# A change to a kernel

A Trainium2 kernel in raw Bass. Each change is traced through the code before it is run; then its result is given, and at the end why.

## The inputs

From the reference program:

~~~python
D_MODEL = 1024
BATCH = 1
SEQ = 512
DEPTH = 2
CHUNK = 64
Q_BLOCK = 128
EPS = 1e-6
NEG_INF = -1e30
MLA_HEADS = 8
QK_NOPE = 64
QK_ROPE = 32
V_HEAD = 64
Q_LORA = 256
KV_LORA = 128
ROPE_THETA = 10000.0
MLA_WIDTH = MLA_HEADS * V_HEAD
POOL_WINDOWS = (2, 4, 8, 16)
POOL_GROUPS = 4
POOL_GROUP_DIM = 64
POOL_WIDTH = POOL_GROUPS * POOL_GROUP_DIM
POOL_MAX_WIN = 16
SGU_BLOCK = 128
SGU_GROUPS = 4
SGU_GROUP_DIM = 64
SGU_WIDTH = SGU_GROUPS * SGU_GROUP_DIM
CONV_K = 3
CONV_WIDTH = 256
N_BRANCH = 4
D_FF = ((8 * D_MODEL + 3 * 256 - 1) // (3 * 256)) * 256
IN_SIZES = (Q_LORA, KV_LORA, QK_ROPE, POOL_WIDTH, SGU_WIDTH, SGU_WIDTH,
            CONV_WIDTH, CONV_WIDTH, CONV_WIDTH, N_BRANCH * D_MODEL)
IN_WIDTH = sum(IN_SIZES)
DEPTH_2 = 1
GRID_W = 64
CTX_LEN = 256
NA_HEADS = 8
NA_HEAD_DIM = 64
NA_WIN_ROWS = 8
NA_WIN_COLS = 16
GLA_HEADS = 4
GLA_DK = 64
GLA_DV = 128
GLA_GATE_RANK = 16
GLA_GATE_TAU = 16.0
GLA_LOG_ALPHA_MIN = -1.0
GLA_CHUNK = 64
N_MOD = 6
def setup_inputs(seed=0):
    out = dict(first_inputs(seed))
    for name, value in second_inputs(seed + 1).items():
        if name != "x":
            out[name + "_2"] = value
    return out
def setup_inputs(seed=0):
    import zlib
    import numpy as np
    out = dict(_drawn_inputs(seed))
    spreads = {}
    factors = {'g_cq': 7.263,
     'g_ckv': 4.575,
     'ctx_2': 5.787,
     'c_ctx_2': 3.493,
     'b_mod_2': 6.276,
     'norm1_g_2': 8.0,
     'norm2_g_2': 8.0,
     'na_q_norm_g_2': 8.0,
     'na_k_norm_g_2': 8.0,
     'na_rpb_2': 8.0,
     'gla_w_alpha_2': 6.223,
     'gla_b_alpha_2': 4.224,
     'gla_norm_g_2': 8.0,
     'w_branch_na_2': 2.981}
    for name, (base, spread) in spreads.items():
        noise = np.random.default_rng([zlib.crc32(name.encode()), seed]).standard_normal(out[name].shape)
        drawn = base * np.exp(spread * noise) if base else spread * noise
        out[name] = __import__('jax').numpy.asarray(drawn.astype(out[name].dtype))
    for name, factor in factors.items():
        out[name] = (out[name] * factor).astype(out[name].dtype)
    return out
~~~

## The kernel

This version passes the check below. Parts that the changes do not touch are left out, as marked.

~~~python
import numpy as np
import concourse.bass as bass
from concourse import mybir
from contextlib import ExitStack
F32 = mybir.dt.float32
F32R = mybir.dt.float32r
ALU = mybir.AluOpType
ACT = mybir.ActivationFunctionType
AXX = mybir.AxisListType.X
P, S, D, KT, TT = 128, 512, 1024, 8, 4
DEPTH, HEADS, FT, CTX = 2, 8, 22, 256
EPS = 1e-6
SCALE_MLA = (64 + 32) ** -0.5
BL = 140
B_CQ, B_KR, B_PIN, B_SU, B_SV, B_CVC, B_CVX, B_CVB = 0, (3, 5), (4, 6), 7, 9, 11, 13, 16
B_UQN, B_UQR, B_UKV, B_HEAD, B_BRA, B_OUT, B_FFN, B_DOWN = 15, 18, 19, 20, 52, 64, 72, 116
# ... lines 17 to 19 left out
USES = [("early", tuple(EARLY_BANK.count(b) for b in range(8))), ("head", (16, 16, 16, 4, 0, 0, 0, 0)),
        ("bra", (4, 4, 4, 4, 0, 0, 0, 0)), ("out", (2, 2, 2, 2, 0, 0, 0, 0)), ("ffn", (11, 11, 11, 11, 0, 0, 0, 0)),
        ("down", (2, 2, 2, 2, 0, 0, 0, 0))]
FIRST_USE, _t = {}, [0] * 8
for _name, _n in USES:
    FIRST_USE[_name] = tuple(_t)
    _t = [a + b for a, b in zip(_t, _n)]
# ... lines 27 to 33 stand in the diff
B2_NA, B2_BRA, B2_OUT, B2_FFN = B2 + N_EARLY, B2 + N_EARLY + 12, B2 + N_EARLY + 24, B2 + N_EARLY + 32
EARLY_2 = [(n, None) for n in ("lr_c", "kgc0", "zc0", "zc1", "zc2", "zc3")]
EARLY_2 += [("lr", 0), ("kg0", 1)] + [(n, None) for n in ("z0", "z1", "z2", "z3", "ks0")]
EARLY_2 += [("kg1", 2), ("kgc1", 2), ("ks1", None)]
EARLY_2 += [(f"vg{j}", 6) for j in range(6)]
# ... lines 39 to 47 left out
IN_TILES = [[(f"att{2 * p + h}_{d}", None) for d in range(2) for h in range(2)] for p in range(2)]
# ... lines 49 to 81 left out
C_IDENT, C_ONES, C_ROPE, C_INV, C_WIN, C_EPS, C_MASKQ, C_MASKK, N_CONST = 0, 128, 256, 768, 800, 802, 803, 931, 1059
class Count:
    def __init__(self, sem):
        self.sem, self.base, self.n, self.outer = sem, 0, 0, []
# ... lines 86 to 97 left out
def build(nc, io):
    NB = io["weights"].shape[0]
    ctx = ExitStack()
    with ctx:
# ... lines 102 to 110 left out
        resid = keep("resid", [P, KT, S])
        act_hi_at, act_lo_at = top[0], top[0] + KT * S * 4
        act_hi, act_lo = keep("act_hi", [P, KT, S], F32R), keep("act_lo", [P, KT, S], F32R)
        w_raw = keep("w_raw", [P, 2, 1024])
        w_hi, w_lo = keep("w_hi", [P, 2, 1024], F32R), keep("w_lo", [P, 2, 1024], F32R)
        tmp = keep("tmp", [P, 4, S])
        params_at = top[0]
        params = keep("params", [P, N_PARAM])
        const = keep("const", [P, N_CONST])
        spread = keep("spread", [P, 8, P])
        root, rroot = keep("root", [P, 8]), keep("rroot", [P, 8])
# ... lines 122 to 126 left out
        cs = keep("cs", [P, 2, 8])
        g_pre = keep("g_pre", [P, 8])
        pick = keep("pick", [P, 8])
# ... lines 130 to 154 left out
        early, _ = region(mix_end[0])
# ... lines 156 to 174 left out
        merge, _ = region(mrg_at)
        mrg_hi, mrg_lo = at("mrg_hi", [P, KT, S], phase + 16384, F32R), merge("mrg_lo", [P, KT, S], F32R)
        raw_hi, raw_lo = at("raw_hi", [P, KT, S], phase, F32R), at("raw_lo", [P, KT, S], phase + KT * S * 4, F32R)
# ... lines 178 to 181 left out
        mod_acc = at("mod_acc", [P, 32, P], act_lo_at)
        high, _ = region(rows_pos[0] + 2 * FT * S * 4)
# ... lines 184 to 188 left out
        y_root, y_rroot = spread[:, 0, :], spread[:, 1, :]
# ... lines 190 to 193 left out
        rstd_row, root_row = squares
# ... lines 195 to 216 left out
        bias = lay("bias", [P, 4, TT, 256], 40)
# ... lines 218 to 234 left out
        ident, ones = const[:, C_IDENT:C_IDENT + P], const[:, C_ONES:C_ONES + P]
        rope = const[:, C_ROPE:C_ROPE + S]
        inv16 = const[:, C_INV:C_INV + 32].rearrange("p (c t) -> p c t", c=2)
        eps = const[:, C_EPS:C_EPS + 1]
# ... lines 239 to 243 left out
        bank = [ctx.enter_context(nc.psum_tensor(f"bank{i}", [P, 512], F32)) for i in range(8)]
        square_acc = bank[5][:, :]
        def sem(name):
            return ctx.enter_context(nc.semaphore(name))
        const_loaded, params_loaded = sem("const_loaded"), sem("params_loaded")
        x_loaded = [sem(f"x_loaded{k}") for k in range(KT)]
        raw_loaded = [sem("raw_loaded0"), sem("raw_loaded1")]
        hi_split, blocks_split, blocks_done = sem("hi_split"), sem("blocks_split"), sem("blocks_done")
        bank_free = [sem(f"bank_free{b}") for b in range(8)]
        x_ready = sem("x_ready")
        y_sq, y_sum, root_done, spread_done, bc_done = (sem(n) for n in (
            "y_sq", "y_sum", "root_done", "spread_done", "bc_done"))
        x_sq, x_summed, x_root = sem("x_sq"), sem("x_summed"), sem("x_root")
# ... lines 257 to 263 stand in the diff
            k_rope_ready = (sem(n) for n in (
                "pooled_ready", "sv_root", "vn_ready", "conv_ready", "small_done", "sgu_ready", "br_hi_ready",
                "br_lo_ready", "q_rope_ready", "k_rope_ready"))
        staged, scored, negmax_ready, prob_ready, prob_turned, prob_t_ready, pv_done, acc_ready = (sem(n) for n in (
            "staged", "scored", "negmax_ready", "prob_ready", "prob_turned", "prob_t_ready", "pv_done", "acc_ready"))
# ... lines 269 to 274 left out
        cs_loaded, cs_ready, mod_used, mods_done, mod_ready = (sem(n) for n in (
            "cs_loaded", "cs_ready", "mod_used", "mods_done", "mod_ready"))
        mod_loaded = [sem(f"mod_loaded{j}") for j in range(4)]
        g_pre_loaded, ident_placed = sem("g_pre_loaded"), sem("ident_placed")
# ... lines 279 to 309 left out
        block = ctx.enter_context(nc.Block())
        @block.sync
        def _(sp):
            weights = io["weights"]
            mods = io["mods"]
# ... lines 315 to 324 stand in the diff
                    for j in range(4):
                        load(BL * l + B_DOWN + 4 * i + j, j % 2)
                        n = 24 * l + 4 * i + j
                        sp.wait_ge(mod_used, n + 3)
                        sp.dma_start(mod_raw[:, j % 2, :], mods[n]).then_inc(mod_loaded[j], 16)
            sp.dma_start(swap, io["swap"]).then_inc(swap_loaded, 16)
            with sp.Fori(B2 // 2, NB // 2) as i:
                for j in range(2):
                    load(2 * i + j, j)
            for b in range(NB // 2 * 2, NB):
                load(b, b % 2)
        @block.gpsimd
        def _(pool):
            def split(b, j):
                nc.gpsimd.tensor_tensor(w_hi[:, j, :], w_raw[:, j, :], one[:, 0:1].to_broadcast([P, 1024]), ALU.mult)\
                    .then_inc(hi_split, 1)
                pool.wait_ge(hi_split, b + 1)
                nc.gpsimd.tensor_tensor(w_lo[:, j, :], w_raw[:, j, :], w_hi[:, j, :].bitcast(F32),
# ... lines 343 to 352 stand in the diff
                        pool.wait_ge(raw_loaded[j], 16 * i + 16)
                        pool.wait_ge(blocks_done, 2 * i + j - 1)
                        split(2 * i + j, j)
            def add_scaled_rows(n):
                for k in range(KT):
                    pool.wait_ge(row_scaled, 8 * n + k + 1)
                    nc.gpsimd.tensor_tensor(resid[:, k, :], resid[:, k, :], tmp[:, k % 4, :], ALU.add)\
                        .then_inc(x_ready, 1)
# ... lines 361 to 366 left out
            for b in range(NB // 2 * 2, NB):
                pool.wait_ge(raw_loaded[b % 2], 16 * (b // 2 + 1))
                pool.wait_ge(blocks_done, b - 1)
                split(b, b % 2)
        @block.tensor
        def _(pe):
# ... lines 373 to 382 left out
            def take(b):
                pe.wait_ge(blocks_split, b + 3)
            def free(b, n):
                pe.wait_ge(bank_free[b], n + 1)
            def strip_sums(out, rows, start=True, stop=True):
                for g in range(TT):
                    last = mm(out[32 * g:32 * g + 32, :], ones[:, 0:32], rows[:, g * P:g * P + P], start=start, stop=stop)
                return last
            def strip_rows(out, strips):
                for g in range(TT):
                    last = mm(out[:, g * P:g * P + P], ident[:, 32 * g:32 * g + 1].to_broadcast([P, P]), strips,
                              start=True, stop=True)
                return last
# ... lines 396 to 398 left out
            def y_norm_last(n):
                pe.wait_ge(y_sq, 8 * n + 8)
                strip_sums(bank[7][:, 0:P], squares[1], start=False).then_inc(y_sum, 1)
# ... lines 402 to 404 left out
            def y_norm_spread(n):
                pe.wait_ge(spread_done, n + 1)
                strip_rows(bank[6], y_rroot).then_inc(bc_done, 1)
            def x_norm_sum(n, k):
                pe.wait_ge(x_sq, 8 * n + k + 1 - KT + len(SQUARED_BY_ACT))
                mm(bank[7][:, :], ones, squares[k % 2], start=(k == 0), stop=(k == KT - 1)).then_inc(x_summed, 1)
            def x_norm_added(n):
                pe.wait_ge(x_summed, 8 * n + KT - 1 + 2)
                strip_sums(bank[7][:, 0:P], sum_sq, stop=False)
            def x_norm_rest(n):
                pe.wait_ge(x_sq, 8 * n + len(SQUARED_BY_ACT))
                strip_sums(bank[7][:, 0:P], squares[(KT - 1) % 2], start=False).then_inc(x_summed, 1)
            def x_norm_total(n):
                pe.wait_ge(x_summed, 8 * n + KT - 1 + 2)
                mm(bank[7][:, :], ones, row_squares[:, KT - 2, :], start=True, stop=True).then_inc(x_summed, 1)
# ... lines 420 to 424 left out
            def high_parts(out, slot, tile, rows_hi, rows_lo, start):
                mm(out, w_hi[:, slot, tile * P:tile * P + P], rows_hi, start=start, stop=False)
                mm(out, w_hi[:, slot, tile * P:tile * P + P], rows_lo, start=False, stop=False)
            def low_part(out, slot, tile, rows_hi, stop):
                return mm(out, w_lo[:, slot, tile * P:tile * P + P], rows_hi, start=False, stop=stop)
            def block_product(b, out, slot, rows_hi, rows_lo, ks, start=True, stop=True, norm=None, each=None,
                              amid=None):
                pe.wait_ge(hi_split, b + 1)
                for t, k in enumerate(ks):
                    high_parts(out, slot, t, rows_hi[:, k, :], rows_lo[:, k, :], start and t == 0)
                    if each is not None:
                        each(k)
                if norm is not None:
                    y_norm_first(norm)
                if amid is not None:
                    amid()
                take(b)
                for t, k in enumerate(ks):
                    last = low_part(out, slot, t, rows_hi[:, k, :], stop and k == ks[-1])
# ... lines 444 to 460 stand in the diff
                    pe.wait_ge(hi_split, b + 1)
                    for k in range(KT):
                        mm(out, w_hi[:, slot, k * P:k * P + P], act_hi[:, k, :], start=(k == 0), stop=False)
                    for k in range(4):
                        mm(out, w_hi[:, slot, k * P:k * P + P], act_lo[:, k, :], start=False, stop=False)
                else:
                    for k in range(4, KT):
                        mm(out, w_hi[:, slot, k * P:k * P + P], act_lo[:, k, :], start=False, stop=False)
                    take(b)
                    for k in range(KT):
                        last = low_part(out, slot, k, act_hi[:, k, :], k == KT - 1)
                    last.then_inc(blocks_done, 1)
            def first_two(b, outs, lo0, slot, signal=True):
                take(b)
                take(b + 1)
# ... lines 476 to 491 left out
            def first_from_raw(b0, odd):
                for j in range(2):
                    b, slot, ks = b0 + j, (j + odd) % 2, range(KT - 1 if j == 0 else KT)
                    pe.wait_ge(hi_split, b + 1)
                    for k in ks:
                        pe.wait_ge(raw_lo_ready, 8 * DEPTH + k + 1)
                        high_parts(bank[j][:, :], slot, k, raw_hi[:, k, :], raw_lo[:, k, :], k == 0)
                        if j == 1 and k == 4:
                            pe.wait_ge(x_rroot, 1)
                            strip_rows(bank[7], y_rroot).then_inc(x_strips, 1)
# ... lines 502 to 505 left out
                    if j == 0:
                        x_norm_added(2 * DEPTH + 1)
                        x_norm_rest(2 * DEPTH + 1)
                        pe.wait_ge(raw_lo_ready, 8 * DEPTH + KT)
                        last = product(bank[j][:, :], slot, KT - 1, raw_hi[:, KT - 1, :], raw_lo[:, KT - 1, :], False, True)
                    last.then_inc(blocks_done, 1)
            def second_two(b0, lo0, odd):
                take(b0)
                for k in range(KT + 2):
# ... lines 515 to 519 left out
                    if k == 2:
                        pe.wait_ge(hi_split, b0 + 2)
# ... lines 522 to 576 left out
            def merging(l, b_bra, which, at, odd=0):
                at_hi, at_lo, _, _, _, _, heads_from = at
# ... lines 579 to 592 left out
            def w_out(l, b_out, which, at, odd=0, norm=None):
                _, _, _, _, m_hi, m_lo, _ = at
# ... lines 595 to 605 left out
            def take_bank(name):
                free(BANK_OF[name], USE_OF[name])
# ... lines 608 to 610 left out
            def mod_sums(half, b):
                for g in range(4):
                    last = mm(bank[b][32 * g:32 * g + 32, :], ones[:, 0:32],
                              mod_acc[:, 16 * half:16 * half + 16, 32 * g:32 * g + 32], start=True, stop=True)
                return last
            def context_sums(t):
                if t in (2, 4):
                    pe.wait_ge(ctx_squared, t // 2)
                    for j in range(4):
                        last = mm(bank[6][:, 0:CTX], ones, ctx_sq[:, j, :], start=(t == 2 and j == 0),
# ... lines 621 to 623 left out
                if k == 8:
                    pe.wait_ge(mod_used, 24 * (DEPTH - 1) + 16 + 4)
                    mod_sums(0, 5).then_inc(mods_first, 1)
            def context(out, slot, ks):
                for k in ks:
# ... lines 629 to 652 stand in the diff
                                  range(4 * half, 4 * half + 4), half == 0, half == 1)
                for u, b in ((4, B_PIN[0]), (5, B_PIN[1]), (6, B_SU), (7, B_SU + 1)):
                    if u < 6:
                        k_r(u - 4)
                    if u == 4 and l > 0:
                        pe.wait_ge(mod_ready, l)
                    if u == 6:
                        out = early_bank(u)
                        pe.wait_ge(hi_split, BL * l + b + 1)
# ... lines 662 to 664 left out
                        take(BL * l + b)
                        for k in range(KT):
                            last = low_part(out[:, :], b % 2, k, act_hi[:, k, :], k == KT - 1)
                        last.then_inc(blocks_done, 1)
                        pe.wait_ge(cq_sq, 3 * l + 3)
                    else:
                        full(BL * l + b, early_bank(u)[:, :], b % 2, (raw_hi, raw_lo) if u < 6 else (act_hi, act_lo))
                    if u == 6:
                        for k in range(2):
                            strip_sums(bank[7][:, 0:P], tmp[:, k, :], start=(k == 0), stop=(k == 1))
                        strip_sums(bank[7][:, P:2 * P], tmp[:, 2, :]).then_inc(cq_ss, 1)
                for half in range(2):
                    slot = (B_SV + half) % 2
                    pe.wait_ge(hi_split, BL * l + B_SV + half + 1)
# ... lines 679 to 1189 left out
        def _(act):
# ... lines 1191 to 1193 left out
            def rows_out(n, b0, per, then=None):
                run(root[:, 4:5], ones[:, 0:1], ACT.Sqrt)
                for t in range(KT):
# ... lines 1197 to 1199 left out
                    run(squares[m % 2], bank[m][:, :], ACT.Square).then_inc(y_sq, 1)
                    if t == KT - 1:
                        act.wait_ge(y_sum, 8 * n + 8 + 2)
                        run(y_root, bank[7][:, 0:P], ACT.Sqrt, bias=eps, scale=1.0 / D).then_inc(root_done, 1)
                    run(y[:, t, :], bank[m][:, :], ACT.Copy).then_inc(bank_free[m], 1)
                    if then is not None:
                        then(t)
            def context_norm(t):
                if t in (0, 2):
# ... lines 1209 to 1212 left out
                    run(ctx_sq[:, :, :], ctx_raw[:, 2 * t:2 * t + 4, :], ACT.Square).then_inc(ctx_squared, 1)
                if t == 4:
                    act.wait_ge(f_lo_ready, FT * DEPTH + 2)
                    act.wait_ge(ctx_ss, 2)
                    run(root_row_c, bank[6][:, 0:CTX], ACT.Sqrt, bias=eps, scale=1.0 / D).then_inc(ctx_root, 1)
                if t == 6:
                    act.wait_ge(blocks_done, BL * (DEPTH - 1) + B_DOWN + 3 * 7 + 1)
                    for k in range(KT):
                        act.wait_ge(ctx_t, k + 1)
                        run(hc_hi[:, k, :], ctx_raw[:, k, :], ACT.Identity, bias=mod(M_SHIFT1C, k)).then_inc(ctx_hi, 1)
            def x_squares(n, updated):
                for k in range(KT):
                    updated(k)
                    act.wait_ge(x_summed, 8 * n + k + 1)
                    run(squares[k % 2], resid[:, k, :], ACT.Square).then_inc(x_sq, 1)
            def x_norm(n):
                act.wait_ge(x_summed, 8 * n + 8 + 2)
                run(root_row, bank[7][:, :], ACT.Sqrt, bias=eps, scale=1.0 / D).then_inc(x_root, 1)
            def apply_hi(l):
                for k in range(KT):
                    act.wait_ge(t_ready, 8 * l + k + 1)
                    run(act_hi[:, k, :], bank[NORM_BANK[k % 2]][:, :], ACT.Copy).then_inc(hi_ready, 1)
            def ffn_one(b0, ordinal, f0, i, j):
                act.wait_ge(blocks_done, b0 + 4 * i + 2 * j + 1)
                run(tmp[:, j, :], bank[2 * j][:, :], ACT.Silu).then_inc(bank_free[2 * j], 1)
                act.wait_ge(bank_free[2 * j + 1], ordinal(2 * j + 1) + i + 2)
                run(f_hi[:, 2 * i + j, :], tmp[:, 2 + j, :], ACT.Copy).then_inc(f_hi_ready, 1)
            def ffn(b0, ordinal, f0):
                with act.Fori(1, FT // 2) as i:
                    for j in range(2):
                        ffn_one(b0, ordinal, f0, i, j)
            def ffn_scaled(b0, ordinal, f0):
                with act.Fori(0, FT // 2) as i:
                    for j in range(2):
                        act.wait_ge(bank_free[2 * j], ordinal(2 * j) + i + 2)
                        run(tmp[:, j, :], tmp[:, j, :], ACT.Silu).then_inc(silu_done, 1)
                        act.wait_ge(f_ready, f0 + 2 * i + j + 1)
                        run(f_hi[:, 2 * i + j, :], tmp[:, 2 + j, :], ACT.Copy).then_inc(f_hi_ready, 1)
            def merging(l, b_bra, which, at):
                at_hi, _, gates, _, m_hi, _, _ = at
                with act.Fori(0, 2) as i:
                    for pr in range(2):
# ... lines 1255 to 1257 left out
                            act.wait_ge(bank_free[2 + j], which("bra", 2 + j, 2 * i + pr, l) + 1)
                            run(gates[:, j, :], bank[j][:, :], ACT.Sigmoid).then_inc(bank_free[j], 1)
                        for j in range(2):
                            m = 4 * i + 2 * pr + j
                            act.wait_ge(mrg_ready, 8 * l + m + 1)
# ... lines 1263 to 1300 stand in the diff
                    run(tmp[:, u, :], cq_raw[:, u, :], ACT.Square).then_inc(cq_sq, 1)
                act.wait_ge(cq_ss, l + 1)
                run(cq_roots[:, 0, :], bank[7][:, 0:P], ACT.Sqrt, bias=eps, scale=1.0 / 256)
                run(cq_roots[:, 1, :], bank[7][:, P:2 * P], ACT.Sqrt, bias=eps, scale=1.0 / 128).then_inc(cq_root, 1)
                for u in (6, 7):
                    act.wait_ge(blocks_done, BL * l + B_SU + u - 5)
                    run(s_u[:, u - 6, :], bank[EARLY_BANK[u]][:, :], ACT.Copy).then_inc(bank_free[EARLY_BANK[u]], 1)
                act.wait_ge(blocks_done, BL * l + B_SV + 2)
                for tt in range(TT):
                    run(cv_b[:, tt // 2, tt % 2 * 256:tt % 2 * 256 + 256], bank[tt][:, 0:256], ACT.Square, accum_out=ss_v[:, tt:tt + 1])
                    run(s_v[:, tt, :], bank[tt][:, 0:256], ACT.Copy).then_inc(bank_free[tt], 1)
                for u in range(8, 12):
                    evacuated(u, l)
                run(root_v[:, :], ss_v[:, :], ACT.Sqrt, bias=eps, scale=1.0 / 256).then_inc(sv_root, 1)
                for j in range(3):
                    act.wait_ge(cqn_t, 3 * l + j + 1)
                    run(br_hi[:, j, :], cq_raw[:, j, :], ACT.Copy).then_inc(cqn_hi, 1)
                for u in (12, 13):
                    act.wait_ge(blocks_done, BL * l + B_CVC + u - 11)
                    run(cv_c[:, u % 2, :], bank[EARLY_BANK[u]][:, :], ACT.Copy).then_inc(bank_free[EARLY_BANK[u]], 1)
                act.wait_ge(blocks_done, BL * l + B_UQN + 1)
                for m in range(4):
                    u = 16 + m
                    run(q_nope[:, m, :], bank[EARLY_BANK[u]][:, :], ACT.Copy).then_inc(bank_free[EARLY_BANK[u]], 1)
                for u in (20, 21):
                    act.wait_ge(blocks_done, BL * l + B_CVB + u - 19)
                    run(cv_b[:, u % 2, :], bank[EARLY_BANK[u]][:, :], ACT.Copy).then_inc(bank_free[EARLY_BANK[u]], 1)
                for j in range(2):
                    act.wait_ge(conv_ready, 2 * l + j + 1)
                    run(br_hi[:, 4 + j, :], bank[6 + j][:, :], ACT.Copy).then_inc(br_hi_ready, 1)
                for m in range(4):
                    u = K_NOPE_USE[m]
                    act.wait_ge(k_nope_done, 4 * l + m + 1)
                    run(k_nope[:, m, :], bank[EARLY_BANK[u]][:, :], ACT.Copy).then_inc(bank_free[EARLY_BANK[u]], 1)
# ... lines 1335 to 1343 left out
                for c in range(2):
                    act.wait_ge(sgu_ready, 2 * l + c + 1)
                    run(br_hi[:, 2 + c, :], bank[EARLY_BANK[36 + c]][:, :], ACT.Copy).then_inc(br_hi_ready, 1)
                with act.Fori(0, HEADS // 2) as i:
                    for s in range(2):
# ... lines 1349 to 1358 left out
                        for qt in range(TT):
                            keys, at_p = (qt + 1) * P, qt * (qt + 1) // 2 * P
                            act.wait_ge(negmax_ready, 4 * h + qt + 1)
                            run(prob[:, at_p:at_p + keys], bank[4 + qt][:, 0:keys], ACT.Exp,
                                bias=negmax[:, qt:qt + 1], scale=SCALE_MLA,
# ... lines 1364 to 1367 left out
                        for kt, at_t in ((1, 512), (2, 896)):
                            act.wait_ge(prob_turned, 4 * h + kt + 1)
                            run(prob_t[:, s, at_t:at_t + (TT - kt) * P], bank[4 + kt][:, 0:(TT - kt) * P],
                                ACT.Copy).then_inc(prob_t_ready, 1)
                    act.wait_ge(pv_done, 4 * l + i + 1)
                    run(oa_hi[:, i, :], bank[3][:, :], ACT.Copy).then_inc(oa_hi_ready, 1)
                merging(l, BL * l + B_BRA, use, merge_1)
                rows_out(2 * l, BL * l + B_OUT, 1)
                for k in range(KT):
                    act.wait_ge(x_ready, 16 * l + 8 + k + 1)
                    if k >= 2:
                        act.wait_ge(lo_ready, 16 * l + 8 + k - 1)
                    run(bank[ROW_BANK[k % 2]][:, :], resid[:, k, :], ACT.Copy, scale=col(G_PRE_FFN, k))\
                        .then_inc(row_in_bank, 1)
                    act.wait_ge(row_in_bank, 16 * l + k + 1)
                    run(act_hi[:, k, :], bank[ROW_BANK[k % 2]][:, :], ACT.Copy).then_inc(hi_ready, 1)
                for k in range(KT):
                    run(row_squares[:, k, :], resid[:, k, :], ACT.Square).then_inc(x_sq, 1)
                x_norm(2 * l + 1)
# ... lines 1387 to 1392 stand in the diff
                if l < DEPTH - 1:
                    act.wait_ge(g_pre_loaded, 16 * (l + 1) + 16)
                    for k in range(KT):
                        act.wait_ge(x_ready, 16 * l + 16 + k + 1)
                        if k >= 2:
                            act.wait_ge(raw_lo_ready, 8 * (l + 1) + k - 1)
                        run(bank[BORDER_BANK[k % 2]][:, :], resid[:, k, :], ACT.Copy, scale=g_pre[:, k:k + 1])\
                            .then_inc(row_in_bank, 1)
                        act.wait_ge(row_in_bank, 16 * l + 8 + k + 1)
                        run(raw_hi[:, k, :], bank[BORDER_BANK[k % 2]][:, :], ACT.Copy).then_inc(raw_hi_ready, 1)
                    for k in range(KT):
                        run(row_squares[:, k, :], resid[:, k, :], ACT.Square).then_inc(x_sq, 1)
                else:
                    def context_out(k):
# ... lines 1407 to 1412 left out
                        act.wait_ge(x_ready, 16 * l + 16 + k + 1)
# ... lines 1414 to 1418 left out
            def apply_hi_mod(n, shift, src=lambda k: tmp[:, k % 4, :]):
                for k in range(KT):
                    act.wait_ge(t_ready, 8 * (DEPTH + n) + k + 1)
                    run(act_hi[:, k, :], src(k), ACT.Identity, bias=mod(shift, k)).then_inc(hi_ready, 1)
# ... lines 1423 to 1436 left out
            run(la[:, :, :], la[:, :, :], ACT.Ln, bias=ones[:, 0:1]).then_inc(ln_ready, 1)
# ... lines 1438 to 1441 left out
            for m in range(4):
# ... lines 1443 to 1451 left out
                run(grid(k_na[:, m, 0:S]), raster, ACT.Copy, scale=sec(S_NAK)).then_inc(bank_free[BANK_OF[f"kn{m}"]], 1)
# ... lines 1453 to 1457 left out
            def values_turned(m):
                ready(act, f"vtc{m}")
                run(v_na[:, 0:4, m * P:m * P + P], bank[BANK_OF[f"vt{m}"]][:, :].rearrange("p (t d) -> p t d", t=4),
                    ACT.Copy).then_inc(bank_free[BANK_OF[f"vt{m}"]], 1)
                run(v_na[:, 4:6, m * P:m * P + P],
                    bank[BANK_OF[f"vtc{m}"]][:, 0:CTX].rearrange("p (t d) -> p t d", t=2),
                    ACT.Copy).then_inc(bank_free[BANK_OF[f"vtc{m}"]], 1)
            for m in range(4):
# ... lines 1466 to 1468 left out
                run(grid(v_feat[:, m % 2, 0:S]), bank[BANK_OF[f"vn{m}"]][:, :].rearrange("p (r g c) -> p r g c", r=8, g=8),
                    ACT.Copy).then_inc(bank_free[BANK_OF[f"vn{m}"]], 1)
# ... lines 1471 to 1476 left out
            for j, c in enumerate((0, 2, 1, 3)):
                start, end = (cum, la) if c < 2 else (la, cum)
                act.wait_ge(exps_ready, j + 1)
                run(k_inv[:, c, :], start[:, c, 0:S], ACT.Exp, scale=-1.0).then_inc(exp_step, 1)
# ... lines 1481 to 1536 left out
            def na_exp(n):
                for s in range(2):
                    j = 2 * (n % 2) + s
                    act.wait_ge(na_negmax, 2 * n + s + 1)
                    run(na_prob[:, n % 2, s, :], bank[4 + 2 * (n % 2) + s][:, :], ACT.Exp, bias=negmax[:, j:j + 1],
                        scale=q_scale[:, 2 * (n // 4) + s, n % 4:n % 4 + 1],
# ... lines 1543 to 1599 left out
        def _(dve):
# ... lines 1601 to 1603 left out
            def did(ins):
                step.inc(ins)
                dve.wait_ge(step.sem, step.value())
# ... lines 1607 to 1626 left out
            def x_norm(n):
                dve.wait_ge(step.sem, x_norm_later(n))
# ... lines 1629 to 1654 left out
            def raw_low(l, k):
                dve.wait_ge(raw_hi_ready, 8 * l + k + 1)
                v.scalar_tensor_tensor(raw_lo[:, k, :], resid[:, k, :], g_pre[:, k:k + 1], raw_hi[:, k, :].bitcast(F32),
                                       ALU.mult, ALU.subtract).then_inc(raw_lo_ready, 1)
            def add_rows(gains, x0, then=None):
                def scaled(k):
                    if k >= 4:
                        dve.wait_ge(x_ready, x0 + k - 3)
# ... lines 1663 to 1666 left out
                for k in range(KT):
                    following = scaled(k + 1) if k < KT - 1 and then is None else None
                    dve.wait_ge(step.sem, there)
                    v.tensor_tensor(resid[:, k, :], resid[:, k, :], tmp[:, k % 4, :], ALU.add).then_inc(x_ready, 1)
# ... lines 1671 to 1674 left out
            def ffn_scaled(rstd_there, b0, ordinal, f0):
                with dve.Fori(0, FT // 2) as i:
                    for j in range(2):
# ... lines 1678 to 1689 left out
                        v.tensor_tensor(f_lo[:, 2 * i + j, :], tmp[:, 2 + j, :], f_hi[:, 2 * i + j, :].bitcast(F32),
                                        ALU.subtract).then_inc(f_lo_ready, 1)
            def ffn_one(b0, ordinal, f0, i, j):
# ... lines 1693 to 1698 left out
                v.tensor_tensor(f_lo[:, 2 * i + j, :], tmp[:, 2 + j, :], f_hi[:, 2 * i + j, :].bitcast(F32),
                                ALU.subtract).then_inc(f_lo_ready, 1)
# ... lines 1701 to 1704 left out
            def merging(l, b_bra, which, at):
                at_hi, at_lo, gates, sums, m_hi, m_lo, _ = at
                with dve.Fori(0, 2) as i:
                    step.enter(i, 4)
                    for pr in range(2):
# ... lines 1710 to 1721 left out
                        for j in range(2):
                            m = 4 * i + 2 * pr + j
                            dve.wait_ge(mrg_hi_ready, 8 * l + m + 1)
                            v.tensor_tensor(m_lo[:, m, :], bank[2 + j][:, :], m_hi[:, m, :].bitcast(F32),
                                            ALU.subtract).then_inc(bank_free[2 + j], 1)
# ... lines 1727 to 1765 left out
                                           bank[6][:, CTX:2 * CTX], ALU.mult, ALU.mult).then_inc(ctx_t, 1)
            def context_low():
                for k in range(KT):
                    if k == 6:
                        dve.wait_ge(blocks_done, BL * (DEPTH - 1) + B_DOWN + 3 * 7 + 2)
# ... lines 1771 to 1778 stand in the diff
            for j in range(4):
                v.memset(credit[:, 28 + j:29 + j], 0.0).then_inc(mod_used, 1)
            for j in range(2):
                v.memset(credit[:, 16 + j:17 + j], 0.0).then_inc(y_sum, 1)
                v.memset(credit[:, 18 + j:19 + j], 0.0).then_inc(x_summed, 1)
# ... lines 1784 to 1808 stand in the diff
                    dve.wait_ge(bank_free[EARLY_BANK[u]], use("early", EARLY_BANK[u], EARLY_NTH[u], l) + 2)
                dve.wait_ge(x_bc, l + 1)
                apply(l)
                dve.wait_ge(blocks_done, BL * l + B_PIN[0] + 1)
                v.tensor_tensor(pin[:, 0, 16:], bank[EARLY_BANK[4]][:, :], rstd_row, ALU.mult)\
# ... lines 1814 to 1819 left out
                did(v.tensor_tensor(bank[3][0:96, :], bank[3][0:96, :], rstd_row[0:96, :], ALU.mult))
                v.tensor_tensor(rope_scr[0:32, 0, :], bank[3][0:32, :], rope[0:32, :], ALU.mult)
                v.tensor_tensor(rope_scr[0:32, 1, :], bank[3][64:96, :], rope[64:96, :], ALU.mult)\
                    .then_inc(bank_free[3], 1)
                dve.wait_ge(blocks_done, BL * l + B_PIN[1] + 1)
                v.tensor_tensor(pin[:, 1, 16:], bank[EARLY_BANK[5]][:, :], rstd_row, ALU.mult)\
# ... lines 1826 to 1837 left out
                v.reciprocal(cq_rroots, cq_roots).then_inc(cq_spread, 1)
# ... lines 1839 to 1907 left out
                for j in range(2):
                    dve.wait_ge(br_hi_ready, 6 * l + 1 + j)
                    v.tensor_tensor(br_lo[:, 4 + j, :], bank[6 + j][:, :], br_hi[:, 4 + j, :].bitcast(F32),
                                    ALU.subtract).then_inc(br_lo_ready, 1)
                stage_qk(0, (1,))
                for c in range(2):
                    dve.wait_ge(br_hi_ready, 6 * l + 3 + c)
                    b = EARLY_BANK[34 + c]
                    v.scalar_tensor_tensor(br_lo[:, c, :], bank[b][:, :], col(POOL_SCALE, c), br_hi[:, c, :].bitcast(F32),
                                           ALU.mult, ALU.subtract).then_inc(br_lo_ready, 1)
# ... lines 1918 to 1926 left out
                for c in range(2):
                    dve.wait_ge(br_hi_ready, 6 * l + 5 + c)
                    b = EARLY_BANK[36 + c]
                    v.tensor_tensor(br_lo[:, 2 + c, :], bank[b][:, :], br_hi[:, 2 + c, :].bitcast(F32),
                                    ALU.subtract).then_inc(br_lo_ready, 1)
# ... lines 1932 to 1994 left out
                def rows_low(k):
                    dve.wait_ge(hi_ready, 8 * (2 * l + 1) + k + 1)
                    v.tensor_tensor(act_lo[:, k, :], bank[ROW_BANK[k % 2]][:, :], act_hi[:, k, :].bitcast(F32),
                                    ALU.subtract).then_inc(lo_ready, 1)
                for k in range(KT):
                    if k >= 4:
                        dve.wait_ge(x_ready, 16 * l + 8 + k - 3)
# ... lines 2002 to 2005 left out
                for k in (KT - 2, KT - 1):
                    rows_low(k)
                squares_total(2 * l + 1, bank[6][:, :])
                rstd_there = x_norm_later(2 * l + 1)
# ... lines 2010 to 2015 stand in the diff
                        dve.wait_ge(ctx_root, 1)
                        v.reciprocal(bank[6][:, CTX:2 * CTX], root_row_c).then_inc(ctx_rstd, 1)
                    if l == DEPTH - 1 and t == 6:
                        context_scaled()
# ... lines 2020 to 2027 left out
                if l < DEPTH - 1:
                    dve.wait_ge(g_pre_loaded, 16 * (l + 1) + 16)
                    def row_low(k):
                        dve.wait_ge(raw_hi_ready, 8 * (l + 1) + k + 1)
                        v.tensor_tensor(raw_lo[:, k, :], bank[BORDER_BANK[k % 2]][:, :], raw_hi[:, k, :].bitcast(F32),
                                        ALU.subtract).then_inc(raw_lo_ready, 1)
                    for k in range(KT):
                        if k >= 4:
                            dve.wait_ge(x_ready, 16 * l + 16 + k - 3)
# ... lines 2037 to 2056 left out
            dve.wait_ge(x_ready, 16 * DEPTH + 8)
            def apply_mod(a, gain, shift):
                def low(k):
# ... lines 2060 to 2062 left out
                    v.scalar_tensor_tensor(act_lo[:, k, :], tmp[:, k % 4, :], mod(shift, k),
                                           act_hi[:, k, :].bitcast(F32), ALU.add, ALU.subtract).then_inc(lo_ready, 1)
# ... lines 2065 to 2121 left out
            for j in range(2):
                read_out(dve, f"kss{j}")
                v.reciprocal(k_rroots[:, 384 * j:384 * j + 384], k_roots[:, 384 * j:384 * j + 384]).then_inc(k_spread, 1)
# ... lines 2125 to 2219 left out
            def na_rows(n):
                p, b = divmod(n, 4)
                for s in range(2):
                    j, scores = 2 * (n % 2) + s, bank[4 + 2 * (n % 2) + s]
                    slot = 2 * (p % 2) + s
                    scale, unscale = (t[:, 2 * p + s, b:b + 1] for t in (q_scale, q_unscale))
# ... lines 2226 to 2483 left out
def kernel(**inputs):
# ... lines 2485 to 2503 left out
    io = {k: nc.dram_tensor(k, v.shape, F32, kind="ExternalInput").ap() for k, v in arrays.items()}
    io["out"] = nc.dram_tensor("out", (KT, P, S), F32, kind="ExternalOutput").ap()
# ... lines 2506 to 2508 left out
~~~

## The check

Each version is built for the chip and then run in the instruction-level simulator with its race detector on. The run must end, and the outputs must be finite and agree with the reference within bounds. A version can fail by a data race, a semaphore race, a deadlock, NaN or inf, wrong values, a read of memory that it has not written, or a refusal by the build. The simulator fills memory that was never written with NaN and refuses most reads of bytes that still belong to an earlier tile.

## Change 1, to the kernel above

~~~diff
--- before.py
+++ after.py
@@ -27,7 +27,7 @@
 BANK_USES = tuple(_t)
 ROW_BANK, BORDER_BANK = (4, 7), (7, 3)
 NORM_BANK = (5, 7)
-SQUARED_BY_ACT = (0, 2, 4, 6, 7)
+SQUARED_BY_ACT = tuple(range(KT))
 Q_ROPE_USE, K_NOPE_USE = (22, 23, 24, 28), (25, 26, 27, 29)
 B2 = DEPTH * BL
 N_EARLY = 25
@@ -257,7 +257,7 @@
         t_ready, hi_ready, lo_ready = sem("t_ready"), sem("hi_ready"), sem("lo_ready")
         raw_hi_ready, raw_lo_ready, x_rstd, x_bc, x_sq_odd, cq_sq = (sem(n) for n in (
             "raw_hi_ready", "raw_lo_ready", "x_rstd", "x_bc", "x_sq_odd", "cq_sq"))
-        x_in_bank = sem("x_in_bank")
+        warm_ready, first_rroot = sem("warm_ready"), sem("first_rroot")
         cq_ss, cq_root, cq_spread, cq_bc, cqn_t, cqn_hi, cqn_lo = (sem(n) for n in (
             "cq_ss", "cq_root", "cq_spread", "cq_bc", "cqn_t", "cqn_hi", "cqn_lo"))
         pooled_ready, sv_root, vn_ready, conv_ready, small_done, sgu_ready, br_hi_ready, br_lo_ready, q_rope_ready, \
@@ -315,10 +315,12 @@
             def load(b, j):
                 sp.wait_ge(blocks_split, b + 1)
                 sp.dma_start(w_raw[:, j, :], weights[b]).then_inc(raw_loaded[j], 16)
+            sp.dma_start(w_raw[:, 0, :], weights[0]).then_inc(raw_loaded[0], 16)
             for k in range(KT):
                 sp.dma_start(resid[:, k, :], io["x"][k]).then_inc(x_loaded[k], 16)
-            with sp.Fori(0, DEPTH) as l:
-                with sp.Fori(0, B_DOWN // 2) as i:
+            sp.dma_start(w_raw[:, 1, :], weights[1]).then_inc(raw_loaded[1], 16)
+            for l in range(DEPTH):
+                with sp.Fori(0 if l else 1, B_DOWN // 2) as i:
                     for j in range(2):
                         load(BL * l + 2 * i + j, j)
                 with sp.Fori(0, (BL - B_DOWN) // 4) as i:
@@ -343,10 +345,7 @@
                                         ALU.subtract).then_inc(blocks_split, 1)
             nc.gpsimd.memset(one[:, 0:1], 1.0).then_inc(blocks_split, 1)
             nc.gpsimd.memset(one[:, 1:2], 1.0).then_inc(blocks_split, 1)
-            pool.wait_ge(blocks_split, 2)
-            for j in range(2):
-                pool.wait_ge(raw_loaded[j], 16)
-                split(j, j)
+            pool.wait_ge(blocks_split, 4)
             def split_pairs(first, end):
                 with pool.Fori(first, end) as i:
                     for j in range(2):
@@ -444,17 +443,18 @@
                 last.then_inc(blocks_done, 1)
             def full(b, out, slot, rows=(act_hi, act_lo), amid=None):
                 block_product(b, out, slot, rows[0], rows[1], range(KT), amid=amid)
-            def full_first(b, out, slot):
+            def first_behind_rows(b, out, slot):
                 pe.wait_ge(hi_split, b + 1)
-                for k in range(KT):
-                    pe.wait_ge(raw_hi_ready, k + 1)
-                    mm(out, w_hi[:, slot, k * P:k * P + P], raw_hi[:, k, :], start=(k == 0), stop=False)
-                take(b)
-                for k in range(KT):
-                    low_part(out, slot, k, raw_hi[:, k, :], False)
-                for k in range(KT):
-                    pe.wait_ge(raw_lo_ready, k + 1)
-                    last = mm(out, w_hi[:, slot, k * P:k * P + P], raw_lo[:, k, :], start=False, stop=(k == KT - 1))
+                for k in range(KT + 1):
+                    if k < KT:
+                        pe.wait_ge(raw_hi_ready, k + 1)
+                        mm(out, w_hi[:, slot, k * P:k * P + P], raw_hi[:, k, :], start=(k == 0), stop=False)
+                        if k == 0:
+                            take(b)
+                        low_part(out, slot, k, raw_hi[:, k, :], False)
+                    if k > 0:
+                        pe.wait_ge(raw_lo_ready, k)
+                        last = mm(out, w_hi[:, slot, k * P - P:k * P], raw_lo[:, k - 1, :], start=False, stop=(k == KT))
                 last.then_inc(blocks_done, 1)
             def half_full(b, out, slot, half):
                 if half == 0:
@@ -629,24 +629,31 @@
                     pe.wait_ge(ctx_lo, k + 1)
                     last = product(out[:, 0:CTX], slot, k, hc_hi[:, k, :], hc_lo[:, k, :], k == 0, k == KT - 1)
                 return last
+            pe.wait_ge(warm_ready, 1)
+            for _ in range(4):
+                mm(bank[7][:, :], mod_acc[:, 0, :], mod_acc[:, 0:4, :], start=True, stop=True)
+            free(0, 0)
+            first_behind_rows(B_CQ, bank[0][:, :], B_CQ % 2)
             pe.wait_ge(const_loaded, 16)
-            mm(bank[7][:, :], ones, rope, start=True, stop=True)
-            for k in range(KT):
-                if k in SQUARED_BY_ACT:
-                    pe.wait_ge(x_sq, SQUARED_BY_ACT.index(k) + 1)
-                else:
-                    pe.wait_ge(x_sq_odd, k // 2 + 1)
-                mm(bank[7][:, :], ones, tmp[:, k % 4, :], start=(k == 0), stop=(k == KT - 1)).then_inc(x_summed, 1)
-            free(0, 0)
-            full_first(B_CQ, bank[0][:, :], B_CQ % 2)
+            def first_square(k):
+                pe.wait_ge(x_sq, k + 1)
+                strip_sums(bank[7][:, 0:P], tmp[:, k % 4, :], k == 0, k == KT - 1).then_inc(x_summed, 1)
+            def first_squares():
+                for k in range(4, KT):
+                    first_square(k)
             free(1, 0)
-            full(B_CQ + 1, bank[1][:, :], (B_CQ + 1) % 2, (raw_hi, raw_lo))
+            block_product(B_CQ + 1, bank[1][:, :], (B_CQ + 1) % 2, raw_hi, raw_lo, range(KT),
+                          each=lambda k: first_square(k - 4) if k >= 4 else None, amid=first_squares)
+            def first_broadcast(k):
+                if k == 4:
+                    pe.wait_ge(first_rroot, 1)
+                    strip_rows(bank[6], y_rroot).then_inc(x_bc, 1)
             for l in range(DEPTH):
                 def early_bank(u):
                     free(EARLY_BANK[u], use("early", EARLY_BANK[u], EARLY_NTH[u], l))
                     return bank[EARLY_BANK[u]]
-                full(BL * l + B_CQ + 2, early_bank(2)[:, :], (B_CQ + 2) % 2, (raw_hi, raw_lo),
-                     (lambda: x_norm_total(2 * l)) if l > 0 else None)
+                block_product(BL * l + B_CQ + 2, early_bank(2)[:, :], (B_CQ + 2) % 2, raw_hi, raw_lo, range(KT),
+                              each=None if l else first_broadcast, amid=(lambda: x_norm_total(2 * l)) if l else None)
                 kr_out = early_bank(3)
                 def k_r(half):
                     block_product(BL * l + B_KR[half], kr_out[:, :], B_KR[half] % 2, raw_hi, raw_lo,
@@ -1263,38 +1270,41 @@
                             run(m_hi[:, m, :], bank[2 + j][:, :], ACT.Copy).then_inc(mrg_hi_ready, 1)
             def out_of(name, dst, func=ACT.Copy, cols=S, part=slice(0, P), at_col=0, **kw):
                 run(dst, bank[BANK_OF[name]][part, at_col:at_col + cols], func, **kw).then_inc(bank_free[BANK_OF[name]], 1)
-            act.dma_start(const[:, :], io["const"]).then_inc(const_loaded, 16)
             act.dma_start(g_pre[:, :], io["g_pre"][0]).then_inc(g_pre_loaded, 16)
             act.dma_start(cs[:, :, :], io["cs"]).then_inc(cs_loaded, 16)
-            act.wait_ge(const_loaded, 16)
-            run(root[:, 5:6], ones[:, 0:1], ACT.Silu)
             def raw_high(l, k):
                 run(raw_hi[:, k, :], resid[:, k, :], ACT.Copy, scale=g_pre[:, k:k + 1]).then_inc(raw_hi_ready, 1)
             act.wait_ge(g_pre_loaded, 16)
+            def weights_high(b):
+                act.wait_ge(raw_loaded[b], 16)
+                run(w_hi[:, b, :], w_raw[:, b, :], ACT.Copy).then_inc(hi_split, 1)
+            weights_high(0)
             for k in range(KT):
-                act.wait_ge(x_ready, k + 1)
-                if k in SQUARED_BY_ACT:
-                    if k >= 4:
-                        act.wait_ge(x_summed, k - 4 + 1 + 2)
-                    run(tmp[:, k % 4, :], resid[:, k, :], ACT.Square).then_inc(x_sq, 1)
-                if k < 4:
-                    raw_high(0, k)
-                elif k > 4:
-                    run(bank[k - 3][:, :], resid[:, k - 1, :], ACT.Copy, scale=g_pre[:, k - 1:k]).then_inc(x_in_bank, 1)
-                    act.wait_ge(x_in_bank, k - 4)
-                    run(raw_hi[:, k - 1, :], bank[k - 3][:, :], ACT.Copy).then_inc(raw_hi_ready, 1)
-            run(bank[5][:, :], resid[:, KT - 1, :], ACT.Copy, scale=g_pre[:, KT - 1:KT]).then_inc(x_in_bank, 1)
-            act.wait_ge(x_in_bank, 4)
-            run(raw_hi[:, KT - 1, :], bank[5][:, :], ACT.Copy).then_inc(raw_hi_ready, 1)
-            act.wait_ge(cs_loaded, 16)
-            run(cs[:, :, :], cs[:, :, :], ACT.Silu).then_inc(cs_ready, 1)
+                act.wait_ge(x_loaded[k], 16)
+                raw_high(0, k)
+                if k == 4:
+                    act.dma_start(const[:, :], io["const"]).then_inc(const_loaded, 16)
+            weights_high(1)
+            for k in range(KT):
+                if k >= 4:
+                    act.wait_ge(x_summed, k - 4 + 1 + 2)
+                run(tmp[:, k % 4, :], resid[:, k, :], ACT.Square).then_inc(x_sq, 1)
+            act.wait_ge(const_loaded, 16)
             run(root[:, 5:6], ones[:, 0:1], ACT.Sqrt)
             for l in range(DEPTH):
-                x_norm(2 * l)
+                if l > 0:
+                    x_norm(2 * l)
+                else:
+                    act.wait_ge(x_summed, 8 + 2)
+                    run(y_root, bank[7][:, 0:P], ACT.Sqrt, bias=eps, scale=1.0 / D).then_inc(x_root, 1)
                 act.wait_ge(x_ready, 16 * l + 8)
                 act.dma_start(params[:, :], io["params"][l]).then_inc(params_loaded, 16)
-                act.wait_ge(x_rstd, l + 1)
-                run(bank[6][:, :], rstd_row, ACT.Copy).then_inc(x_bc, 1)
+                if l > 0:
+                    act.wait_ge(x_rstd, l + 1)
+                    run(bank[6][:, :], rstd_row, ACT.Copy).then_inc(x_bc, 1)
+                else:
+                    act.wait_ge(x_bc, 1)
+                    run(rstd_row, bank[6][:, :], ACT.Copy).then_inc(x_rstd, 1)
                 apply_hi(l)
                 for u in range(3):
                     act.wait_ge(bank_free[u], use("early", u, 0, l) + 2)
@@ -1387,6 +1397,9 @@
                 if l == DEPTH - 1:
                     act.dma_start(ctx_raw[:, :, :], io["ctx"]).then_inc(ctx_loaded, 16)
                     act.dma_start(second[:, :], io["second"]).then_inc(second_loaded, 16)
+                if l == 0:
+                    act.wait_ge(cs_loaded, 16)
+                    run(cs[:, :, :], cs[:, :, :], ACT.Silu).then_inc(cs_ready, 1)
                 ffn_scaled(BL * l + B_FFN, lambda b: use("ffn", b, 0, l), FT * l)
                 act.dma_start(g_pre[:, :], io["g_pre"][l + 1]).then_inc(g_pre_loaded, 16)
                 rows_out(2 * l + 1, BL * l + B_DOWN, 3, context_norm if l == DEPTH - 1 else None)
@@ -1771,8 +1784,7 @@
                     dve.wait_ge(ctx_hi, k + 1)
                     v.scalar_tensor_tensor(hc_lo[:, k, :], ctx_raw[:, k, :], mod(M_SHIFT1C, k),
                                            hc_hi[:, k, :].bitcast(F32), ALU.add, ALU.subtract).then_inc(ctx_lo, 1)
-            did(v.memset(pick[:, :], 0.0))
-            did(v.memset(pick[:, 3:4], 1.0))
+            v.memset(mod_acc[:, 0:4, :], 1.0).then_inc(warm_ready, 1)
             for b in range(8):
                 v.memset(credit[:, b:b + 1], 0.0).then_inc(bank_free[b], 1)
             v.memset(mx[:, :], 0.0).then_inc(acc_ready, 1)
@@ -1784,25 +1796,24 @@
             for j in range(2):
                 v.memset(negmax[:, j:j + 1], 0.0).then_inc(f_lo_ready, 1)
                 v.memset(rinv[:, j:j + 1], 0.0).then_inc(mrg_lo_ready, 1)
+            def weights_low(b):
+                dve.wait_ge(hi_split, b + 1)
+                v.tensor_tensor(w_lo[:, b, :], w_raw[:, b, :], w_hi[:, b, :].bitcast(F32), ALU.subtract)\
+                    .then_inc(blocks_split, 1)
+            dve.wait_ge(blocks_split, 2)
+            weights_low(0)
+            dve.wait_ge(g_pre_loaded, 16)
             for k in range(KT):
                 dve.wait_ge(x_loaded[k], 16)
                 v.memset(credit[:, 20 + k:21 + k], 0.0).then_inc(x_ready, 1)
-                if k not in SQUARED_BY_ACT:
-                    if k >= 4:
-                        dve.wait_ge(x_summed, k - 4 + 1 + 2)
-                    v.tensor_tensor(tmp[:, k % 4, :], resid[:, k, :], resid[:, k, :], ALU.mult).then_inc(x_sq_odd, 1)
-                    if k == 3:
-                        dve.wait_ge(g_pre_loaded, 16)
-                    if k >= 3:
-                        for j in (k - 3, k - 2):
-                            raw_low(0, j)
-            for k in range(4, KT):
-                dve.wait_ge(raw_hi_ready, k + 1)
-                v.tensor_tensor(raw_lo[:, k, :], bank[k - 2][:, :], raw_hi[:, k, :].bitcast(F32), ALU.subtract)\
-                    .then_inc(raw_lo_ready, 1)
+                raw_low(0, k)
+            weights_low(1)
             for l in range(DEPTH):
                 dve.wait_ge(x_root, 2 * l + 1)
-                v.reciprocal(rstd_row, root_row).then_inc(x_rstd, 1)
+                if l > 0:
+                    v.reciprocal(rstd_row, root_row).then_inc(x_rstd, 1)
+                else:
+                    v.reciprocal(y_rroot, y_root).then_inc(first_rroot, 1)
                 dve.wait_ge(x_rstd, l + 1)
                 latent(l, 0)
                 def evacuated(u):
@@ -2010,6 +2021,8 @@
                 ffn_scaled(rstd_there, BL * l + B_FFN, lambda b: use("ffn", b, 0, l), FT * l)
                 dve.wait_ge(f_lo_ready, FT * l + FT + 2)
                 def beside(t):
+                    if l == 0 and t == 0:
+                        dve.wait_ge(cs_ready, 1)
                     if l < DEPTH - 1 or t < KT - 1:
                         modulation(l, range(3 * t, 3 * t + 3))
                     if l == DEPTH - 1 and t == 5:
~~~

### Trace

1. The hunks, in order.
 - `SQUARED_BY_ACT` grows from 5 entries to 8.
 - Semaphore `x_in_bank` goes; `warm_ready` and `first_rroot` arrive.
 - SP: `w_raw` 0 and 1 load without a wait; the layer loop becomes Python; the first `Fori` starts at 1.
 - Pool: it waits `blocks_split` 4 and no longer splits blocks 0 and 1.
 - PE helper: `full_first` becomes `first_behind_rows` (bank 0).
 - PE start: warm matmuls from `mod_acc` into bank 7; squares as strips in bank 7; broadcast into bank 6 with `x_bc`.
 - ACT: `weights_high`, all eight `raw_high`, all eight squares, a later `const` DMA, new layer-0 norm.
 - ACT: the `cs` Silu moves before layer 0's `ffn_scaled`.
 - DVE: the `pick` memsets go; `mod_acc` memset; `weights_low`, `raw_low` for all k, reciprocal into `y_rroot`; a `cs_ready` wait in `beside`.

2. `x_sq` count. Eight increments now precede norm 1, where five did. `x_norm_sum` waits `8 * n + k + 1 - KT + len(SQUARED_BY_ACT)`: at n=1, k=0 that is 9, the ninth increment. The old value was 6, the sixth. `x_norm_rest` at n=1 waits 16 = 8+8. The printed users follow the constant. Waits on `x_sq` or `x_sq_odd` in omitted lines cannot be checked.

3. Weight loads. Slot 0 gets block 0 and `raw_loaded[0]` 16; slot 1 likewise. SP's first looped `load` has i=1, b=2 and waits `blocks_split` 3. Could it overwrite `w_raw[:, 0]` under a reader? The counter gets 2 from Pool's memsets; DVE waits for 2, then `weights_low(0)` makes 3 after `hi_split` 1. Both readers are finished at 3. `load(3)` needs 4, after `weights_low(1)`. The last trip, i=57, loads blocks 114 and 115; B_DOWN = 116 follows. In layer 1, `Fori(0, ...)` begins at block 140. The count is complete.

4. Pool. `pool.wait_ge(blocks_split, 4)` implies `hi_split` 2, since `weights_low(1)` waits for that. Pool's later increments of both counters therefore follow the other engines' increments, and no threshold can be met by the wrong increment. At i=1, j=0 it waits `raw_loaded[0]` 32, which block 2's load gives, and `blocks_done` 1. The `split_pairs` calls are omitted, but the removed code had handled exactly blocks 0 and 1.

5. Warm matmuls. `mod_acc` is [128,32,128] fp32, 16384 bytes per partition, on `act_lo`'s bytes. `v.memset(mod_acc[:, 0:4, :], 1.0)` writes 512 columns; PE reads 128 and 512 of them after `warm_ready`. The output is one 2 KiB bank. Could DVE's later `act_lo` writes race with the PE reads? The Trainium skill's tensor page says matmuls start and complete in program order. The layer-0 `x_bc` increment comes from a later matmul, ACT waits on it before `x_rstd`, and DVE waits on `x_rstd` before `apply`. The chain orders them.

6. First block. `hi_split` 1 comes from ACT. At k=0 PE waits `raw_hi_ready` 1, starts bank 0, then `take(0)` waits `blocks_split` 3, and the low product follows. At k=1 it waits `raw_lo_ready` 1 and uses weight columns 0:128. At k=8 only the low rows of tile 7 remain, with `stop`. Every tile receives three products. DVE supplies `raw_lo` k after `x_loaded[k]`, `g_pre_loaded` and `raw_hi_ready` k+1; ACT supplies `raw_hi` after `x_loaded[k]` and `g_pre_loaded`. Neither waits on PE here.

7. Squares and a possible cycle. ACT issues squares 0 to 3 freely. PE, in block 1 at k=4, waits `x_sq` 1 and sums square 0, taking `x_summed` from its credited 2 to 3. ACT's square 4 waits `4 - 4 + 1 + 2` = 3 before reusing `tmp` slot 0. Square 7 waits 6, the fourth sum. PE's k=7 sums square 3; `amid` sums 4 to 7, ending at 10. Then `take(1)` waits `blocks_split` 4, which DVE gives after `raw_low(0, 7)`, independent of squares. The queues advance.

8. Bank 7 sums. `strip_sums` puts group g in partitions 32g to 32g+31, starting at k=0 and stopping at 7. On the skill's PSUM page `first_mm` clears bank × written quadrant, so the four starts do not disturb one another. Interleaved block-1 matmuls use bank 1. ACT reads bank 7 after `x_summed` 10.

9. Broadcast. ACT writes `y_root`, `x_root` 1; DVE writes `y_rroot`, `first_rroot`; PE in block 2 at k=4 runs `strip_rows(bank[6], y_rroot)`. Selecting row 32g yields sum strip g in columns 128g. Its four starts accumulate nothing, and clearing bits leaves data. ACT waits `x_bc` 1, copies to `rstd_row`, increments `x_rstd`; DVE waits `x_rstd` 1 before `latent`. Could ACT and DVE collide on bank 6? DVE's wait follows ACT's read. Layer 1 raises both counters to 2, as its `l + 1` waits expect. Does PE stall in block 2 for something behind it? The eight sums were issued in block 1, and `x_ready` 8 is already given by DVE, so no.

10. `const`. It is now requested after `raw_high` 4. Earlier ACT work takes `g_pre`, `resid` and weights; the squares pass no `const` operand. PE waits `const_loaded` before `ones`, ACT before its Sqrt and `eps`. DVE's `rope` use follows `x_rstd`, hence ACT's wait. The body of `run` is omitted; the constant table has no zero column it would need.

11. `cs`. DVE waits `cs_ready` 1 at l=0, t=0 before `modulation`. ACT makes it before its FFN loop, from a DMA issued at start. The printed `beside` calls cover 24 modulations in layer 0, all after that wait. An omitted earlier DVE wait on `cs_ready` would matter; none is printed.

12. Removed parts. `x_in_bank` banks 2 to 5 are no longer written early, so no reader remains among the printed lines. `pick` has no printed reader; omitted lines might have one. The two dropped `did` calls alter `step`, whose values are computed by `Count`.

13. Operand legality. ACT and DVE write F32R `w_hi` and `w_lo` in SBUF from fp32, as Pool did; ACT reads PSUM bank 6 into SBUF. All are allowed routes, and Pool touches no PSUM.

14. No fault survives. The riskiest new access is the shared split of blocks 0 and 1 over ACT, DVE and Pool, closed by `pool.wait_ge(blocks_split, 4)` and DVE's `dve.wait_ge(hi_split, b + 1)`. What remains is an omitted use of `pick`, `x_sq_odd` or `cs_ready`. The forecast is that this version will pass.

Verdict before the run: it passes the check (chance of passing: 82 in 100).

### Result

The version passed the check.

## Why change 1 passed

A near version failed with a semaphore race:

~~~text
SemaphoreRace: DVE (I-10548) increments semaphore 113:blocks_split from 2 to 3 and is not ordered after SP (I-177)'s wait for it >= 2, which can be met by Pool (I-421) (incremented it to 2) and also by this update: on hardware the wait may pass after either.
~~~

From that version to this one:

~~~diff
--- before.py
+++ after.py
@@ -316,8 +316,8 @@
                 sp.wait_ge(blocks_split, b + 1)
                 sp.dma_start(w_raw[:, j, :], weights[b]).then_inc(raw_loaded[j], 16)
-            load(0, 0)
+            sp.dma_start(w_raw[:, 0, :], weights[0]).then_inc(raw_loaded[0], 16)
             for k in range(KT):
                 sp.dma_start(resid[:, k, :], io["x"][k]).then_inc(x_loaded[k], 16)
-            load(1, 1)
+            sp.dma_start(w_raw[:, 1, :], weights[1]).then_inc(raw_loaded[1], 16)
             for l in range(DEPTH):
                 with sp.Fori(0 if l else 1, B_DOWN // 2) as i:
@@ -346,4 +346,5 @@
             nc.gpsimd.memset(one[:, 0:1], 1.0).then_inc(blocks_split, 1)
             nc.gpsimd.memset(one[:, 1:2], 1.0).then_inc(blocks_split, 1)
+            pool.wait_ge(blocks_split, 4)
             def split_pairs(first, end):
                 with pool.Fori(first, end) as i:
@@ -1800,4 +1801,5 @@
                 v.tensor_tensor(w_lo[:, b, :], w_raw[:, b, :], w_hi[:, b, :].bitcast(F32), ALU.subtract)\
                     .then_inc(blocks_split, 1)
+            dve.wait_ge(blocks_split, 2)
             weights_low(0)
             dve.wait_ge(g_pre_loaded, 16)
~~~

The easy place to break is `blocks_split`, which now has two early incrementers: Pool's two `one` memsets (to 2) and DVE's `weights_low` (to 3 and 4).

In the near version SP still waited there through `load(1, 1)`, at `b + 1` = 2. Its DVE had no wait for 2, so `weights_low(0)` could raise the counter ordered neither after that wait nor after Pool's second increment, which the wait counted. The message names this pair: DVE raises 2 to 3, while SP's wait for 2 can be met by Pool or by that update.

Three edits close it. The direct `sp.dma_start` for blocks 0 and 1 removes SP's waits for 1 and 2, so SP's first wait is `load(2)` at 3. `dve.wait_ge(blocks_split, 2)` puts both Pool memsets before DVE's increments. `pool.wait_ge(blocks_split, 4)` puts Pool's later increments after DVE's second. Values 3 and 4 therefore come only from DVE. That second increment needs `hi_split` 2, so the same Pool wait orders `hi_split` behind ACT's two increments.

The rule, that a wait must not be meetable by an increment ordered neither after it nor after the increments it counted, fits the message. Which of the three edits would suffice alone is not run. Dropping SP's waits leaves no early overwrite: the two slots hold nothing before those first loads.

On a chip. No chip run of this version is shown, and a pass in the simulator leaves that open.

The trace in hindsight. The forecast was right. Steps 3 and 4 decided it: SP's first looped wait is 3, DVE waits for 2 first, Pool waits for 4. Step 3 asked only about overwriting `w_raw`, and step 14's closing lines omit `dve.wait_ge(blocks_split, 2)` and SP's direct loads, the edits nearest to the race the message names; the general claim about thresholds stands in step 4. Step 14 and step 11 each have a false wording, though neither bears on the verdict: step 14 counts Pool among the engines that split blocks 0 and 1, which step 1 rightly says Pool no longer does, and step 11 calls the `beside` calls printed, where only its definition is. Steps 2, 4, 10, 11 and 12 leaned on left-out lines; the pass settles for the checker that hidden uses of `pick`, `x_sq_odd` or `cs_ready` do no harm there.

To carry over. When the first work of a split is handed to another engine that increments the same semaphore, check each small threshold on it: every increment that the wait does not count but that could meet it in place of one it counts must be ordered after the wait or after the increments it counts, by waits such as those on DVE and Pool here.
